# A change to a kernel

A Trainium2 kernel in raw Bass. Each change is traced through the code before it is run; then its result is given, and at the end why.

## The inputs

From the reference program:

~~~python
D_MODEL = 1024
BATCH = 1
SEQ = 256
DEPTH = 2
PLE_DIM = 256
R_HEADS = 4
R_DK = 64
R_DV = 128
R_CHUNK = 128
ROPE_BASE = 10000.0
M_HEADS = 4
M_DK = 64
M_DV = 128
M_CHUNK = 64
M_CONV = 4
AB_MIX = R_HEADS * R_DV + M_HEADS * M_DV
AB_SIZES = (R_HEADS * R_DK, R_HEADS * R_DK, R_HEADS * R_DV, R_HEADS * R_DV,
            M_HEADS * M_DK, M_HEADS * M_DK, M_HEADS * M_DV, M_HEADS * M_DV,
            M_HEADS, M_HEADS)
AB_COLS = sum(AB_SIZES)
N_HEADS = 16
N_KV_GROUPS = 2
HEAD_DIM = 64
CMP_BLOCK = 32
CMP_STRIDE = 16
CMP_HIDDEN = 256
SLC_BLOCK = 64
N_SELECT = 16
WINDOW = 512
Q_BLOCK = 128
NSA_SIZES = (N_HEADS * HEAD_DIM,) + (N_KV_GROUPS * HEAD_DIM,) * 6 + (N_HEADS * 3,)
NSA_COLS = sum(NSA_SIZES)
D_FF = 2816
FFN_CONV = 3
NEG = -1e30
BIG = 1e30
EPS = 1e-6
GRID_W = 64
CTX_LEN = 256
N_EVEN = (DEPTH + 1) // 2
N_ODD = DEPTH // 2
FOURIER_GROUPS = 4
FOURIER_GROUP_DIM = 128
FOURIER_WIDTH = FOURIER_GROUPS * FOURIER_GROUP_DIM
CONV_GROUPS = 4
CONV_WIDTH = 512
def setup_inputs(seed=0):
    out = dict(first_inputs(seed))
    for name, value in second_inputs(seed + 1).items():
        if name != "x":
            out[name + "_2"] = value
    return out
def setup_inputs(seed=0):
    import zlib
    import numpy as np
    out = dict(_drawn_inputs(seed))
    spreads = {}
    factors = {'ab_conv_b': 4.736,
     'ab_ret_norm_g': 5.344,
     'ab_ig_b': 8.0,
     'ab_m_norm_g': 5.768,
     'nsa_norm_g': 7.436,
     'nsa_q_norm_g': 8.0,
     'nsa_k_norm_g': 8.0,
     'nsa_cmp_pos_k': 8.0,
     'nsa_gate_b': 6.603,
     'ffn_norm_g': 2.882,
     'ffn_conv_b': 4.158,
     'ple_norm_g': 4.304,
     'ple_gate_norm_g': 8.0,
     'ctx_2': 13.323,
     'b_mod_2': 5.339,
     'norm_mix_g_2': 7.407,
     'norm_ffn_g_2': 36.559,
     'q_norm_g_2': 64.0,
     'k_norm_g_2': 64.0,
     'sink_logit_2': 8.0,
     'b_router_g_2': 57.612,
     'b_router_e_2': 64.0,
     'nsa_cmp_pos_v': 5.985,
     'c_ctx_2': 2.701}
    for name, (base, spread) in spreads.items():
        noise = np.random.default_rng([zlib.crc32(name.encode()), seed]).standard_normal(out[name].shape)
        drawn = base * np.exp(spread * noise) if base else spread * noise
        out[name] = __import__('jax').numpy.asarray(drawn.astype(out[name].dtype))
    for name, factor in factors.items():
        out[name] = (out[name] * factor).astype(out[name].dtype)
    return out
~~~

## The kernel

This version passes the check below. Parts that the changes do not touch are left out, as marked.

~~~python
from contextlib import ExitStack
import numpy as np
import concourse.bass as bass
from concourse import mybir
F32 = mybir.dt.float32
I32 = mybir.dt.int32
U32 = mybir.dt.uint32
ALU = mybir.AluOpType
ACT = mybir.ActivationFunctionType
AXX = mybir.AxisListType.X
P = 128
D = 1024
# ... lines 13 to 19 left out
NE = 32
# ... lines 21 to 23 left out
PAIRS = NE // 2
# ... lines 25 to 129 left out
def build_program(nc, a, out, table, PARAM_AT, stop=None):
    ctx = ExitStack()
    with ctx:
# ... lines 133 to 162 left out
        def upto(who, key):
            return table.get((who, key), 1)
        def wait(eng, who, key):
            eng.wait_ge(sems[who], upto(who, key))
# ... lines 167 to 285 left out
        LIST = sb("token_of_slot", PAIRS, I32)
# ... lines 287 to 291 left out
        def freed(eng, tile):
            wait(eng, "dve" if tile.startswith("mod") else "pe", tile + ".used")
# ... lines 294 to 298 left out
        class Tensor:
            def __init__(self, eng):
                self.eng = eng
                self.p = Progress("pe", sems["pe"], eng, table)
                self.banks = {}
            def take(self, b, who, key):
                if b in self.banks:
                    wait(self.eng, *self.banks[b])
                self.banks[b] = (who, key)
# ... lines 308 to 348 left out
        def norm_dve(dv, p, name, tiles, g, shift=None, scaled=()):
# ... lines 350 to 353 left out
        def norm_columns(dv, p, name, tiles, g, shift=None):
# ... lines 355 to 376 left out
        def rows(te, name, t, bank, reader, n=512, c0=0, src=None, tag=None, last=False, kc=KC, k0=0, within=(-1, None)):
# ... lines 378 to 1002 left out
        def nsa_pe(te):
# ... lines 1004 to 1098 left out
            for w in range(n + 2):
# ... lines 1100 to 1116 left out
                if w >= 2:
# ... lines 1118 to 1131 left out
                    for u in range(2):
                        wait(pe, ("dve", "act")[u], f"nsa.pt{v}{u}")
# ... lines 1134 to 1349 left out
        def em_pe(te):
# ... lines 1351 to 1355 left out
            def columns(nm, b0, who):
                w = te.weights(f"em.{nm}").rearrange("p (k n) -> p k n", k=8)
                for c in range(4):
                    te.take(b0 + c, who, f"em.{nm}{c}")
# ... lines 1360 to 1397 left out
        def residual(dv, p, tag, who, src, t, n, gate, key, buf):
# ... lines 1399 to 1454 left out
        def at_pe(te):
# ... lines 1456 to 1479 left out
            for w in range(n + 2):
# ... lines 1481 to 1495 left out
                if w >= 2:
# ... lines 1497 to 1509 left out
                    for u in range(2):
                        wait(pe, ("dve", "act")[u], f"at.pt{v}{u}")
# ... lines 1512 to 1682 left out
        class Experts:
# ... lines 1684 to 1749 left out
            def sp(self, sp, tiles):
                for n in range(6 * PAIRS):
                    self.load_weights(sp, n)
                for i, (name, parts) in enumerate(tiles[:4]):
                    sp.wait_ge(sems["pe"], upto("pe", self.done_with(6 * PAIRS - MSLOTS + i)))
                    load_tile(sp, name, parts)
                sp.wait_ge(sems["dve"], upto("dve", self.L + ".over"))
                sp.wait_ge(sems["pe"], upto("pe", f"{self.L}.out1.{PAIRS - 1}"))
# ... lines 1758 to 1771 left out
            def pe_turn(self, te, c):
                pe, p, L, b = te.eng, te.p, self.L, c % 2
                pe.wait_ge(self.rows_in[b], 16 * (c // 2) + 16 * b)
                if c >= 1:
                    pe.wait_ge(sems["act"], upto("act", f"{L}.xt0.{c - 1}"))
                    pe.wait_ge(sems["dve"], upto("dve", f"{L}.xt1.{c - 1}"))
                for hf in range(2):
                    for j in range(4):
                        m = pe.transpose(PS[:, hf, P * j:P * j + P], XG[:, b, 512 * hf + P * j:512 * hf + P * j + P], ident)
                    p.step(m, f"{L}.turn{hf}.{c}")
            def pe_first(self, te):
                pe, p, L, nt = te.eng, te.p, self.L, self.nt
                pe.wait_ge(sems["dve"], upto("dve", f"{L}.sel"))
                for hf in range(2):
                    for j in range(4):
                        for t in range(nt):
                            m = pe.matmul(PS[:, hf, P * j:P * j + P], XM[:, t, 512 * hf + P * j:512 * hf + P * j + P],
                                          self.SEL[:, t].rearrange("p h r -> p (h r)"), start=t == 0, stop=t == nt - 1)
                    p.step(m, f"{L}.turn{hf}.0")
            def pe_hidden(self, te, c, q):
                pe, p, L = te.eng, te.p, self.L
                self.loaded(pe, c, q)
                if q == 0:
                    pe.wait_ge(sems["act"], upto("act", f"{L}.xt0.{c}"))
                if c >= 1:
                    wait(pe, *(("act", f"{L}.silu.{c - 1}") if q == 0 else ("dve", f"{L}.prod.{c - 1}")))
                w = [self.slot(c, q, h).rearrange("p (k n) -> p k n", k=8) for h in range(2)]
                for k in range(KC):
                    if (q, k) == (0, 4):
                        pe.wait_ge(sems["dve"], upto("dve", f"{L}.xt1.{c}"))
                    for h in range(2):
                        m = pe.matmul(PS[64 * h:64 * h + 64, 2 + q, :], XT[c % 2][k // 4][:, k % 4, 64 * h:64 * h + 64], w[h][:, k, :],
                                      start=k == 0, stop=k == KC - 1)
                p.step(m, f"{L}.hid{2 * q + 1}.{c}")
            def pe_out(self, te, c):
                pe, p, L = te.eng, te.p, self.L
                pe.wait_ge(sems["dve"], upto("dve", f"{L}.prod.{c}"))
                for j in range(4):
                    m = pe.transpose(PS[:, 4, P * j:P * j + P], HP[:, j::4], ident)
                p.step(m, f"{L}.hidt.{c}")
                self.loaded(pe, c, 2)
                pe.wait_ge(sems["act"], upto("act", f"{L}.hgt.{c}"))
                w = [self.slot(c, 2, h).rearrange("p (j n) -> p j n", j=4) for h in range(2)]
                for n in range(2):
                    if c >= 1:
                        wait(pe, *(("act", f"{L}.yb0.{c - 1}"), ("dve", f"{L}.yb1.{c - 1}"))[n])
                    for j in range(4):
                        for h in range(2):
                            m = pe.matmul(PS[64 * h:64 * h + 64, 6 + n, :], HGT[:, j, 64 * h:64 * h + 64], w[h][:, j, 512 * n:512 * n + 512],
                                          start=j == 0, stop=j == 3)
                    p.step(m, f"{L}.out{n}.{c}")
            def pe(self, te):
                pe, p, L = te.eng, te.p, self.L
                def logits(t):
                    rows(te, f"{L}.r", t, 4 + t, ("dve", f"{L}.lg{t}"), n=36, last=t == self.nt - 1)
                def token_rows(t):
                    pe.wait_ge(sems["dve"], upto("dve", f"n.{L}.ht{t}"))
                    for hf in range(2):
                        b = 2 * (t % 2) + hf
                        te.take(b, "act", f"{L}.xm{t}{hf}")
                        for j in range(4):
                            m = pe.transpose(PS[:, b, P * j:P * j + P], HT[:, 4 * hf + j, P * t:P * t + P], ident)
                        p.step(m, f"{L}.xmt{t}{hf}")
                te.norm = f"n.{L}"
                logits(0)
                if self.nt == 4:
                    norm_pe(te, f"n.{L}", (2,))
                    logits(1)
                    norm_pe(te, f"n.{L}", (3,))
                    logits(2)
                    logits(3)
                    early = 0
                else:
                    token_rows(0)
                    norm_pe(te, f"n.{L}", (1,))
                    logits(1)
                    early = 1
                for t in range(early, self.nt):
                    token_rows(t)
                nt, b = self.nt, 4
                pe.wait_ge(sems["dve"], upto("dve", f"{L}.ct"))
                te.take(b, "dve", f"{L}.rk")
                ones, blocks = cst("ones")[:, 0:P], PS[:, b, 0:32 * (nt + 1)].rearrange("p (t e) -> p t e", e=NE)
                pe.matmul(blocks, cst("before"), self.CT, start=True, stop=False)
                for t in range(nt):
# ... lines 1857 to 1866 stand in the diff
                for t, k in choices:
                    for h in range(2):
                        m = pe.matmul(PS[64 * h:64 * h + 64, 5, 0:PAIRS], self.HR[:, t, k, :], self.OHT[:, t, k, h::2],
                                      start=(t, k) == choices[0], stop=(t, k) == choices[-1])
                p.step(m, f"{L}.lists")
# ... lines 1872 to 1880 stand in the diff
                n = pe.value_load(OVF[0:1, 16:17], min_val=0, max_val=15)
                with pe.If(n > 0):
                    pe.wait_ge(self.o_rows, 16)
                    with pe.Fori(0, n) as j:
                        pe.wait_ge(self.y, j + 1)
                        pe.wait_ge(self.selected, 3 * j + 3)
                        for t in range(self.nt):
                            for h in range(2):
                                m = pe.matmul(PS[64 * h:64 * h + 64, 0, :], self.OS[:, t, :], self.OXM[:, t, 512 * h:512 * h + 512],
                                              start=t == 0, stop=t == self.nt - 1)
                        m.then_inc(self.picked, 1)
                        pe.wait_ge(self.xa, j + 1)
                        for i in range(4):
                            m = pe.transpose(PS[:, 1, P * i:P * i + P], OXA[:, P * i:P * i + P], ident)
                        m.then_inc(self.t1, 1)
                        pe.wait_ge(self.o_loaded, 48 * j + 48)
                        pe.wait_ge(self.xt, j + 1)
                        w1, w3 = [self.o_slots[i].rearrange("p (k n) -> p k n", k=8) for i in range(2)]
                        for k in range(KC):
                            pe.matmul(PS[0:64, 2, :], OXT[:, k, :], w1[:, k, :], start=k == 0, stop=k == KC - 1)
                            m = pe.matmul(PS[64:128, 2, :], OXT[:, k, :], w3[:, k, :], start=k == 0, stop=k == KC - 1)
                        m.then_inc(self.m1, 1)
                        pe.wait_ge(self.h, j + 1)
                        for i in range(4):
                            m = pe.transpose(PS[:, 4, P * i:P * i + P], OH13[:, i::4], ident)
                        m.then_inc(self.t2, 1)
                        pe.wait_ge(self.g, j + 1)
                        w2 = self.o_slots[2].rearrange("p (j n) -> p j n", j=4)
                        for i in range(4):
                            pe.matmul(PS[0:64, 6, :], OHG[:, i, :], w2[:, i, 0:512], start=i == 0, stop=i == 3)
                            m = pe.matmul(PS[64:128, 6, :], OHG[:, i, :], w2[:, i, 512:1024], start=i == 0, stop=i == 3)
                        m.then_inc(self.m2, 1)
                with pe.Else():
                    pass
                pe.wait_ge(sems["act"], upto("act", f"{L}.stored"))
            def act_xt(self, ac, p, c):
                ac.wait_ge(sems["pe"], upto("pe", f"{self.L}.turn0.{c}"))
                p.step(ac.activation(XT[c % 2][0], PS[:, 0, :].rearrange("p (j r) -> p j r", j=4), ACT.Copy), f"{self.L}.xt0.{c}")
            def act(self, ac, p, after):
                L = self.L
                norm_act(ac, p, f"n.{L}", range(self.nt), after)
                for t in range(self.nt):
                    for hf in range(2):
                        ac.wait_ge(sems["pe"], upto("pe", f"{L}.xmt{t}{hf}"))
                        p.step(ac.activation(XM[:, t, 512 * hf:512 * hf + 512], PS[:, 2 * (t % 2) + hf, :], ACT.Copy), f"{L}.xm{t}{hf}")
                ac.wait_ge(sems["dve"], upto("dve", f"{L}.gsub"))
                p.step(ac.activation(self.G2, self.G2, ACT.Exp), f"{L}.gexp")
                ac.wait_ge(sems["dve"], upto("dve", f"{L}.d"))
                p.step(ac.activation(self.g0, self.g0, ACT.Exp), f"{L}.dexp")
                self.act_xt(ac, p, 0)
                for c in range(PAIRS):
                    ac.wait_ge(sems["pe"], upto("pe", f"{L}.hid1.{c}"))
                    if c >= 1:
                        ac.wait_ge(sems["dve"], upto("dve", f"{L}.prod.{c - 1}"))
                    p.step(ac.activation(HS, PS[:, 2, :], ACT.Silu), f"{L}.silu.{c}")
                    if c + 1 < PAIRS:
                        self.act_xt(ac, p, c + 1)
                    ac.wait_ge(sems["pe"], upto("pe", f"{L}.hidt.{c}"))
                    p.step(ac.activation(HGT, PS[:, 4, :].rearrange("p (j r) -> p j r", j=4), ACT.Copy), f"{L}.hgt.{c}")
                    ac.wait_ge(sems["pe"], upto("pe", f"{L}.out0.{c}"))
                    if c >= 1:
                        ac.wait_ge(self.y_stored[0], 16 * c)
                    p.step(ac.activation(YB[:, 0, :], PS[:, 6, :], ACT.Copy), f"{L}.yb0.{c}")
                    p.settle()
                    ac.dma_start(yb_dram[P * c:P * c + P, 0:512], YB[:, 0, :]).then_inc(self.y_stored[0], 16)
                    ac.wait_ge(sems["dve"], upto("dve", f"{L}.yb1.{c}"))
                    ac.dma_start(yb_dram[P * c:P * c + P, 512:1024], YB[:, 1, :]).then_inc(self.y_stored[1], 16)
                for b in range(2):
                    ac.wait_ge(self.y_stored[b], 16 * PAIRS)
                ac.activation(SM[0:1, 831:832], cst("ones", 1)[:, 0:1], ACT.Copy).then_inc(self.y, 1)
                ac.wait_ge(sems["dve"], upto("dve", L + ".over"))
                n = ac.value_load(OVF[0:1, 16:17], min_val=0, max_val=15)
                with ac.If(n > 0):
                    with ac.Fori(0, n) as j:
                        ac.wait_ge(self.picked, j + 1)
                        ac.activation(OXA, PS[:, 0, :], ACT.Copy).then_inc(self.xa, 1)
                        ac.wait_ge(self.t1, j + 1)
                        ac.activation(OXT.rearrange("p (h j) r -> p j h r", h=2), PS[:, 1, :].rearrange("p (j h r) -> p j h r", j=4, h=2),
                                      ACT.Copy).then_inc(self.xt, 1)
                        ac.wait_ge(self.t2, j + 1)
                        ac.activation(OHS, PS[:, 4, :].rearrange("p (j r) -> p j r", j=4)[:, :, 0:64], ACT.Silu).then_inc(self.sl, 1)
                        ac.wait_ge(self.m2, j + 1)
                        ac.activation(OYB, PS[:, 6, :], ACT.Copy).then_inc(self.y, 1)
                        ac.wait_ge(self.y, j + 2)
                        row = CAP * NE + CAP * j
                        for hf in range(2):
                            ac.dma_start(yb_dram[bass.ds(row, CAP), 512 * hf:512 * hf + 512], OYB[64 * hf:64 * hf + 64, :]).then_inc(self.o_stored, 16)
                        ac.wait_ge(self.o_stored, 32 * j + 32)
                with ac.Else():
                    pass
                p.step(ac.activation(SM[0:1, 830:831], cst("ones", 1)[:, 0:1], ACT.Copy), f"{L}.stored")
                norm_table(ac, p)
                for t in range(self.nt + 1):
                    if t < self.nt:
                        ac.wait_ge(self.gathered[t][0], 16)
                        y0 = YG[:, t, 0, :]
                        p.step(ac.activation(y0, y0, ACT.Copy, scale=GWK[:, 2 * t:2 * t + 1]), f"{L}.y0{t}")
                    if t >= 1 and self.following:
                        ac.wait_ge(sems["dve"], upto("dve", f"{L}.x{t - 1}"))
                        if t >= 3:
                            ac.wait_ge(sems["pe"], upto("pe", f"{self.following}.tr{t - 3}1"))
                        norm_act_tile(ac, p, self.following, t - 1)
            def columns(self, dv, p, t):
                norm_columns(dv, p, f"n.{self.L}", (t,), lambda t: MODC[:, self.l, t // 2, 4, :], lambda t: MODC[:, self.l, t // 2, 3, :])
            def dve_xt(self, dv, p, c):
                dv.wait_ge(sems["pe"], upto("pe", f"{self.L}.turn1.{c}"))
                p.step(dv.tensor_copy(XT[c % 2][1], PS[:, 1, :].rearrange("p (j r) -> p j r", j=4)), f"{self.L}.xt1.{c}")
            def dve(self, dv, p):
                L, nt, l = self.L, self.nt, self.l
                def do(instr, *key):
                    p.step(instr, *key)
                    p.settle()
                def logits(t):
                    dv.wait_ge(sems["pe"], upto("pe", f"{L}.r.t{t}"))
                    p.step(dv.tensor_tensor(self.LG[:, t], PS[:, 4 + t, 0:36], prm(f"b_rt{l}"), ALU.add), f"{L}.lg{t}")
                if nt == 4:
                    self.columns(dv, p, 2)
                norm_scale(dv, p, f"n.{L}", nt - 1)
                self.columns(dv, p, nt - 1)
                dv.wait_ge(sems["pe"], upto("pe", f"n.{L}.tr{nt - 1}1"))
                p.step(dv.memset(self.CT[:, nt, :], 0.0))
                for t in range(nt):
                    logits(t)
                p.settle()
                iota = cst("iota")[:, 0:NE]
                bc = lambda v, n: v.unsqueeze(2).to_broadcast([P, v.shape[1], n])
                gl, el = self.LG[:, :, 0:4], self.LG[:, :, 4:36]
                i4 = iota[:, 0:4].unsqueeze(1).to_broadcast([P, nt, 4])
                do(dv.tensor_reduce(self.gm, gl, AXX, ALU.max))
                p.step(dv.tensor_tensor(self.G2, gl, bc(self.gm, 4), ALU.subtract), f"{L}.gsub")
                do(dv.tensor_tensor(self.GO, gl, bc(self.gm, 4), ALU.is_equal))
                do(dv.scalar_tensor_tensor(out=self.GO, in0=self.GO, scalar=-64.0, in1=i4, op0=ALU.mult, op1=ALU.add))
                do(dv.tensor_reduce(self.gm, self.GO, AXX, ALU.min))
                do(dv.tensor_tensor(self.GO, self.GO, bc(self.gm, 4), ALU.not_equal))
                e4 = el.rearrange("p t (g e) -> p t g e", g=4)
                for t in range(nt):
                    p.step(dv.scalar_tensor_tensor(out=e4[:, t], in0=self.GO[:, t].unsqueeze(2).to_broadcast([P, 4, 8]), scalar=NEG,
                                                   in1=e4[:, t], op0=ALU.mult, op1=ALU.add))
                p.settle()
                for t in range(nt):
                    p.step(dv.max(self.M8[:, t], el[:, t]))
                p.settle()
                for t in range(nt):
                    p.step(dv.max_index(EIDX[:, 8 * t:8 * t + 8], self.M8[:, t], el[:, t]))
                p.settle()
                p.step(dv.tensor_copy(self.IF, EIDX[:, 0:8 * nt].rearrange("p (t n) -> p t n", t=nt)))
                do(dv.tensor_tensor(self.g0.unsqueeze(2), self.M8[:, :, 1:2], self.M8[:, :, 0:1], ALU.subtract), f"{L}.d")
                do(dv.tensor_tensor(self.OH, self.IF[:, :, 0:2].unsqueeze(3).to_broadcast([P, nt, 2, NE]),
                                    iota.unsqueeze(1).unsqueeze(1).to_broadcast([P, nt, 2, NE]), ALU.is_equal))
                do(dv.tensor_tensor(self.CT[:, 0:nt, :], self.OH[:, :, 0, :], self.OH[:, :, 1, :], ALU.add), f"{L}.ct")
                four = lambda v, n: v.unsqueeze(3).to_broadcast([P, nt, 2, n])
                row_of = lambda v, n: v[:, 0:n].unsqueeze(1).unsqueeze(1).to_broadcast([P, nt, 2, n])
                per_choice = lambda table_: table_.to_broadcast([P, nt, 2, NE])
                p.step(dv.tensor_tensor(self.OHT, self.OH, cst("token")[:, 0:nt].unsqueeze(2).unsqueeze(3).to_broadcast([P, nt, 2, NE]), ALU.mult))
                dv.wait_ge(sems["pe"], upto("pe", f"{L}.rank"))
                rank = PS[:, 4, 0:32 * nt].rearrange("p (t e) -> p t e", t=nt)
                do(dv.scalar_tensor_tensor(out=self.FIRST, in0=rank[:, :, 0:2], scalar=1.0, in1=self.CT[:, 0:nt, 0:2], op0=ALU.add, op1=ALU.mult))
                p.step(dv.tensor_tensor(self.SEL, four(self.FIRST, CAP), cst("iota")[:, 1:CAP + 1].unsqueeze(1).unsqueeze(1).to_broadcast([P, nt, 2, CAP]),
                                        ALU.is_equal), f"{L}.sel")
                do(dv.tensor_tensor(self.TM, self.OH, per_choice(rank.unsqueeze(2)), ALU.mult))
                do(dv.tensor_reduce(self.rk, self.TM, AXX, ALU.add))
                p.step(dv.tensor_tensor(self.HR, four(self.rk, CAP), row_of(cst("iota"), CAP), ALU.is_equal), f"{L}.hot")
                p.step(dv.tensor_copy(self.CNT, PS[:, 4, 32 * nt:32 * nt + 32]), f"{L}.rk")
                self.dve_xt(dv, p, 0)
                dv.wait_ge(sems["pe"], upto("pe", f"{L}.lists"))
                do(dv.tensor_scalar(LIST[:, 0:PAIRS], PS[:, 5, 0:PAIRS], float(NO_TOKEN), None, ALU.add), f"{L}.list")
                dv.wait_ge(sems["act"], upto("act", f"{L}.gexp"))
                do(dv.tensor_reduce(self.gv, self.G2, AXX, ALU.add))
                do(dv.reciprocal(self.gv, self.gv))
                dv.wait_ge(sems["act"], upto("act", f"{L}.dexp"))
                do(dv.tensor_scalar(self.tmp, self.g0, 1.0, None, ALU.add))
                do(dv.reciprocal(self.tmp, self.tmp))
                do(dv.tensor_tensor(self.tmp, self.tmp, self.gv, ALU.mult))
                do(dv.tensor_copy(self.GW[:, :, 0:1], self.tmp.unsqueeze(2)))
                do(dv.tensor_tensor(self.GW[:, :, 1:2], self.tmp.unsqueeze(2), self.g0.unsqueeze(2), ALU.mult))
                BIG = 1.5 * 2 ** 23
                c_if = self.IF[:, :, 0:2]
                p.step(dv.tensor_scalar(self.EX, self.CNT, -1.0 - (CAP - 1) / 2, 1.0 / CAP, ALU.add, ALU.mult))
                do(dv.tensor_scalar(self.qq, self.rk, -(CAP - 1) / 2, 1.0 / CAP, ALU.add, ALU.mult))
                p.step(dv.tensor_scalar(self.EX, self.EX, BIG, None, ALU.add))
                do(dv.tensor_scalar(self.qq, self.qq, BIG, None, ALU.add))
                p.step(dv.tensor_scalar(self.EX, self.EX, -BIG, 0.0, ALU.add, ALU.max))
                do(dv.tensor_scalar(self.qq, self.qq, -BIG, None, ALU.add))
                do(dv.tensor_tensor_scan(self.END, cst("ones")[:, 0:32], self.EX, 0.0, ALU.mult, ALU.add))
                do(dv.tensor_tensor(self.STA, self.END, self.EX, ALU.subtract))
                p.step(dv.tensor_tensor(self.TM, self.OH, per_choice(self.STA.unsqueeze(1).unsqueeze(1)), ALU.mult))
                p.step(dv.scalar_tensor_tensor(out=self.rk, in0=self.qq, scalar=-float(CAP), in1=self.rk, op0=ALU.mult, op1=ALU.add))
                p.step(dv.scalar_tensor_tensor(out=self.sl_, in0=self.qq, scalar=float(NE - 1), in1=c_if, op0=ALU.add, op1=ALU.subtract))
                do(dv.tensor_scalar(self.ov, self.qq, 1.0, None, ALU.min))
                do(dv.tensor_reduce(self.st, self.TM, AXX, ALU.add))
                do(dv.tensor_tensor(self.st, self.st, self.sl_, ALU.add))
                do(dv.tensor_tensor(self.st, self.st, self.ov, ALU.mult))
                do(dv.tensor_tensor(self.st, self.st, c_if, ALU.add))
                do(dv.scalar_tensor_tensor(out=self.rb, in0=self.st, scalar=float(CAP), in1=self.rk, op0=ALU.mult, op1=ALU.add))
                do(dv.tensor_copy(ROWS[:, 0:2 * nt].rearrange("p (t k) -> p t k", t=nt), self.rb), f"{L}.rows")
                dv.tensor_scalar(self.rb, self.rb, -float(CAP * NE), None, ALU.add).then_inc(self.selected, 1)
                do(dv.tensor_copy(self.EO[:, 16:17], self.END[0:1, 31:32]))
                do(dv.tensor_copy(GWK[:, 0:2 * nt].rearrange("p (t k) -> p t k", t=nt), self.GW))
                do(dv.tensor_tensor(self.EC, self.END[0:1].unsqueeze(1).to_broadcast([1, 16, 32]),
                                    iota[0:1, 0:16].unsqueeze(2).to_broadcast([1, 16, 32]), ALU.is_le))
                do(dv.tensor_reduce(self.EO[:, 0:16], self.EC, AXX, ALU.add))
                do(dv.tensor_scalar(self.EO[:, 0:16], self.EO[:, 0:16], float(NE - 1), None, ALU.min))
                do(dv.tensor_copy(OVF[0:1, 0:17], self.EO[:, 0:17]), L + ".over")
                for c in range(PAIRS):
                    dv.wait_ge(sems["pe"], upto("pe", f"{L}.hid3.{c}"))
                    dv.wait_ge(sems["act"], upto("act", f"{L}.silu.{c}"))
                    p.step(dv.tensor_tensor(HP, HS, PS[:, 3, :], ALU.mult), f"{L}.prod.{c}")
                    if c + 1 < PAIRS:
                        self.dve_xt(dv, p, c + 1)
                    dv.wait_ge(sems["pe"], upto("pe", f"{L}.out1.{c}"))
                    if c >= 1:
                        dv.wait_ge(self.y_stored[1], 16 * c)
                    p.step(dv.tensor_copy(YB[:, 1, :], PS[:, 7, :]), f"{L}.yb1.{c}")
                n = dv.value_load(OVF[0:1, 16:17], min_val=0, max_val=15)
                with dv.If(n > 0):
                    with dv.Fori(0, n) as j:
                        dv.wait_ge(self.selected, 3 * j + 1)
                        dv.tensor_tensor(self.ohit, four(self.rb, CAP), row_of(cst("iota"), CAP), ALU.is_equal).then_inc(self.selected, 1)
                        dv.wait_ge(self.selected, 3 * j + 2)
                        dv.tensor_tensor(self.OS, self.ohit[:, :, 0, :], self.ohit[:, :, 1, :], ALU.add).then_inc(self.selected, 1)
                        dv.tensor_scalar(self.rb, self.rb, -float(CAP), None, ALU.add).then_inc(self.selected, 1)
                        dv.wait_ge(self.m1, j + 1)
                        dv.tensor_copy(OH13, PS[:, 2, :]).then_inc(self.h, 1)
                        dv.wait_ge(self.sl, j + 1)
                        dv.tensor_tensor(OHG, OHS, PS[:, 4, :].rearrange("p (j r) -> p j r", j=4)[:, :, 64:128], ALU.mult).then_inc(self.g, 1)
                with dv.Else():
                    pass
                dv.wait_ge(gate_loaded[1 + 2 * l], 32)
                for t in range(nt + 1):
                    if t < nt:
                        y0, y1 = YG[:, t, 0, :], YG[:, t, 1, :]
                        dv.wait_ge(self.gathered[t][1], 16)
                        dv.wait_ge(sems["act"], upto("act", f"{L}.y0{t}"))
                        do(dv.scalar_tensor_tensor(out=y0, in0=y1, scalar=GWK[:, 2 * t + 1:2 * t + 2], in1=y0, op0=ALU.mult, op1=ALU.add))
                        do(dv.tensor_tensor(y0, y0, GB[:, t // 2, :], ALU.mult))
                        p.step(dv.tensor_tensor(X[:, t, :], X[:, t, :], y0, ALU.add), f"{L}.x{t}", *([L + ".end"] if t == nt - 1 else []))
                    if t >= 1 and self.following:
                        norm_scale(dv, p, self.following, t - 1)
            def pool(self, po):
                L = self.L
                for t in range(self.nt):
                    po.wait_ge(sems["act"], upto("act", f"{L}.xm{t}0"))
                    po.wait_ge(sems["act"], upto("act", f"{L}.xm{t}1"))
                    po.dma_start(xm_dram[P * t:P * t + P, :], XM[:, t, :]).then_inc(self.xm_written, 16)
                po.wait_ge(sems["dve"], upto("dve", f"{L}.list"))
                po.wait_ge(self.xm_written, 16 * self.nt)
                for c in range(1, PAIRS):
                    po.wait_ge(sems["pe"], upto("pe", f"{L}.turn1.{max(c - 2, 0)}"))
                    po.indirect_dma_start(XG[:, c % 2, :], None, xm_dram[:, :], bass.IndirectOffsetOnAxis(ap=LIST[:, c:c + 1], axis=0),
                                          bounds_check=4 * P - 1, oob_is_err=False).then_inc(self.rows_in[c % 2], 16)
                po.wait_ge(sems["dve"], upto("dve", f"{L}.rows"))
                if self.l == 0:
                    po.wait_ge(zeroed, 16 * 4)
                po.wait_ge(sems["act"], upto("act", f"{L}.stored"))
                for t in range(self.nt):
                    for k in range(2):
                        po.indirect_dma_start(YG[:, t, k, :], None, yb_dram[:, :],
                                              bass.IndirectOffsetOnAxis(ap=ROWS[:, 2 * t + k:2 * t + k + 1], axis=0))\
                            .then_inc(self.gathered[t][k], 16)
        moe = [Experts(0, 4, "em.res13", "n.mix1" if on("at") else None), Experts(1, 2, "at.res11", None)] if on("moe0") else None
        def moe_zero_fill(po):
            po.memset(ZERO, 0.0).then_inc(zero_set, 1)
            po.wait_ge(zero_set, 1)
            pieces = [yb_dram[NE * CAP + 256 * q:][0:256] for q in range(4)]
            for q, rows_ in enumerate(pieces):
                po.wait_ge(sems["pe"], upto("pe", f"nsa.s{2 * q}0"))
                po.dma_start(rows_.rearrange("(p n) (h c) -> p (n h) c", p=P, h=16), ZERO.unsqueeze(1).to_broadcast([P, 32, 64]))\
                    .then_inc(zeroed, 16)
        def gate_rows(po, j, layer, v):
            for r in range(2):
                po.dma_start(GB[:, r, :], mod_dram[layer, r:r + 1, D * v:D * v + D].to_broadcast([P, D])).then_inc(gate_loaded[j], 16)
        @block.sync
        def _(sp):
            sp.dma_start(X[:, 0:2, :], a["x"].rearrange("o (t p) d -> p (o t) d", p=P)).then_inc(x_loaded, 16)
            sp.dma_start(CST[:, 0:P + 1], a["consts"][:, 0:P + 1]).then_inc(ident_loaded, 16)
            sp.dma_start(PRM[:, :], a["params"]).then_inc(params_loaded, 16)
            for i_, (name, parts) in enumerate(stream[:moe_at[0]]):
                load_tile(sp, name, parts)
                if i_ == 1:
                    sp.dma_start(CST[:, P + 1:], a["consts"][:, P + 1:]).then_inc(consts_loaded, 16)
                if i_ == 8:
                    sp.dma_start(X[:, 2:4, :], a["ctx_2"].rearrange("o (t p) d -> p (o t) d", p=P)).then_inc(ctx_loaded, 16)
            if on("moe0"):
                moe[0].sp(sp, stream[moe_at[0]:moe_at[1]])
            if on("out"):
                moe[1].sp(sp, [])
            for t in range(2):
                sp.wait_ge(sems["dve"], upto("dve", f"moe1.x{t}" if on("out") else "end"))
                sp.dma_start(out[0, P * t:P * t + P, :], X[:, t, :]).then_inc(out_sem, 16)
            sp.wait_ge(out_sem, 32)
        @block.gpsimd
        def _(po):
            p = Progress("pool", sems["pool"], po, table)
            for i in range(2):
                po.dma_start(GB[:, i, :], a["ple_norm_g"][i:i + 1, :].to_broadcast([P, D])).then_inc(emb_sem[i], 16)
            if on("mod"):
# ... lines 2177 to 2295 left out
~~~

## The check

Each version is built for the chip and then run in the instruction-level simulator with its race detector on. The run must end, and the outputs must be finite and agree with the reference within bounds. A version can fail by a data race, a semaphore race, a deadlock, NaN or inf, wrong values, a read of memory that it has not written, or a refusal by the build. The simulator fills memory that was never written with NaN and refuses most reads of bytes that still belong to an earlier tile.

## Change 1, to the kernel above

~~~diff
--- before.py
+++ after.py
@@ -1857,10 +1857,10 @@
                     m = pe.matmul(blocks[:, t + 1:nt + 1, :], ones, self.CT[:, t:t + 1, :].to_broadcast([P, nt - t, NE]),
                                   start=False, stop=t == nt - 1)
                 p.step(m, f"{L}.rank")
-                for who in te.banks.values():
-                    wait(pe, *who)
+                for b in range(4):
+                    wait(pe, *te.banks[b])
+                self.pe_first(te)
                 te.banks = {}
-                self.pe_first(te)
                 pe.wait_ge(sems["dve"], upto("dve", f"{L}.hot"))
                 te.take(5, "dve", f"{L}.list")
                 choices = [(t, k) for t in range(self.nt) for k in range(2)]
@@ -1872,9 +1872,12 @@
                 for c in range(PAIRS):
                     self.pe_hidden(te, c, 0)
                     self.pe_hidden(te, c, 1)
-                    if c + 1 < PAIRS:
+                    late = self.nt == 2 and c == 0
+                    if c + 1 < PAIRS and not late:
                         self.pe_turn(te, c + 1)
                     self.pe_out(te, c)
+                    if late:
+                        self.pe_turn(te, 1)
                 pe.wait_ge(sems["dve"], upto("dve", L + ".over"))
                 pe.wait_ge(sems["act"], upto("act", f"{L}.yb0.{PAIRS - 1}"))
                 pe.wait_ge(sems["dve"], upto("dve", f"{L}.yb1.{PAIRS - 1}"))
~~~

### Trace

1. The hunks, in order.
 - Hunk 1a: the loop over `te.banks.values()` becomes waits on `te.banks[0..3]` only. The waits on the holders of banks 4 to 7 go, and with them `("dve", L.rk)` on bank 4.
 - Hunk 1b: `self.pe_first(te)` now precedes `te.banks = {}`. It writes PSUM banks 0 and 1 and reads XM and SEL.
 - Hunk 2: with `late = self.nt == 2 and c == 0`, `pe_turn(te, 1)` moves from before `pe_out(te, 0)` to after it. It touches XG[:, 1], PSUM banks 0 and 1, and the keys turn0.1 and turn1.1. Only layer 1, built as `Experts(1, 2, ...)`, has nt == 2.

2. Hunk 1a: do the keys 0..3 exist? `b = 2 * (t % 2) + hf` in `token_rows` gives banks 0,1 for t=0 and 2,3 for t=1. With nt=4, t=2 and t=3 take them again. All four are present in both layers, with the last holder on act, xm{t}{hf}. The final xm wait also covers every earlier XM half, since act counts in order. So `pe_first` reads finished XM, and its `{L}.sel` wait covers SEL.

3. Does dropping the bank 4 wait expose the rank read? Until `{L}.rk`, dve reads bank 4 (rank, then CNT). Meanwhile PE writes banks 0, 1 in `pe_first`, 5 for the lists, and 2, 3 in `pe_hidden`. Bank 4 is written next by `pe_out`, behind `wait_ge(... f"{L}.prod.{c}")`. On dve, prod.0 comes after the CNT copy that carries rk, so these accesses are ordered.

4. Bank 5 held logits t=1, read by dve at lg1. The list matmuls sit behind `{L}.hot`, later on dve than lg1. `te.take(5, ...)` finds an empty dictionary, but the hot wait does the ordering. Banks 6 and 7 (lg2, lg3 when nt=4) are first written in `pe_out`, after prod.0 and hgt.0, which pass earlier dve and act reads in program order.

5. Could running `pe_first` earlier spoil SEL? Until rk, dve writes TM, rk, HR and CNT. Formerly all of these came before `pe_first` read SEL, so overlap would already have destroyed it. The storage lines for XT are left out, so no alias through the earlier xt0.0 write can be judged. Hunk 1 shows no fault on the printed lines.

6. Hunk 2, layer 0: nt=4, so `late` is False for every c, and the order hidden, turn, out is unchanged for c=0 and a middle c=7, as is hidden, out for c=15.

7. Hunk 2, layer 1, c=0. PE's queue becomes: hid1.0, hid3.0, then `pe_out(te, 0)` (wait prod.0, hidt.0, `self.loaded`, wait `act` `{L}.hgt.0`, out0.0, out1.0), then turn0.1, turn1.1. Does anything that `pe_out(0)` waits for need turn.1?
 - prod.0 on dve waits only for hid3.0 and silu.0, and comes before `self.dve_xt(dv, p, c + 1)`. It is reachable.
 - hgt.0 on act: the loop runs `p.step(... f"{L}.silu.{c}")`, then `if c + 1 < PAIRS: self.act_xt(ac, p, c + 1)`, and only then waits hidt and issues hgt.

8. For c=0, `act_xt(ac, p, 1)` begins `ac.wait_ge(sems["pe"], upto("pe", f"{self.L}.turn0.{c}"))` with c=1. The pe semaphore must therefore reach the count of turn0.1. In the new order that step follows out1.0, so its count exceeds those of hidt.0, out0.0 and out1.0. PE stops at hidt.0's count because `pe_out` stands at `wait hgt.0`. Act stands at turn0.1 and never reaches hgt.0.

9. Might a stale count in `table` let act through? If the table is rebuilt with the new order, act waits for a count beyond hidt.0. An old table would have put turn0.1 after hid3.0, and hidt.0 would satisfy the numbers wrongly. The table's filling is left out; keys recorded by `p.step` at issue are what the printed code shows, so the new count applies. No other printed PE instruction can raise that semaphore while PE stands still. The dve side joins: after prod.0, `dve_xt` waits turn1.1, also behind the blocked `pe_out`.

10. For c=1 and beyond the order is the old one, but it is never reached in layer 1.

11. Weighing: hunk 1's narrowed waits are covered by sel, hot and prod.0. Hunk 2 closes a cycle, PE waiting for hgt.0, act waiting for turn0.1, and turn0.1 queued behind that PE wait. It holds on every schedule once layer 1's experts start. The forecast is a deadlock in the second expert layer.

Verdict before the run: it deadlocks (chance of passing: 3 in 100).

### Result

The version deadlocked.

~~~text
DeadlockException: Deadlock detected!
simulate(): machine quiescent with 45 timeline(s) still parked — deadlock:
  core 0 I-10254: parked on SemWait { wait: SyncWait { sync_type: semaphore, id: 101, ant_name: Some("act_done"), wait_mode: sem_ge_imm, wait_value: Some(497), wait_reg: None }, receive_overhead_ns: 29 }
  core 0 I-2222: parked on SemWait { wait: SyncWait { sync_type: semaphore, id: 100, ant_name: Some("pe_done"), wait_mode: sem_ge_imm, wait_value: Some(590), wait_reg: None }, receive_overhead_ns: 8 }
[cut]
~~~

## Trying a fix

Step 8 found it: `act_done` at 497 is likely PE's wait for hgt.0, and `pe_done` at 590 likely a wait for turn0.1 or turn1.1. The cut message names no key. The repair must let act issue hgt.0 before waiting for turn0.1, keeping the late turn.

~~~diff
--- before.py
+++ after.py
@@ -1937,8 +1937,11 @@
                         ac.wait_ge(sems["dve"], upto("dve", f"{L}.prod.{c - 1}"))
                     p.step(ac.activation(HS, PS[:, 2, :], ACT.Silu), f"{L}.silu.{c}")
-                    if c + 1 < PAIRS:
+                    late = self.nt == 2 and c == 0
+                    if c + 1 < PAIRS and not late:
                         self.act_xt(ac, p, c + 1)
                     ac.wait_ge(sems["pe"], upto("pe", f"{L}.hidt.{c}"))
                     p.step(ac.activation(HGT, PS[:, 4, :].rearrange("p (j r) -> p j r", j=4), ACT.Copy), f"{L}.hgt.{c}")
+                    if late:
+                        self.act_xt(ac, p, 1)
                     ac.wait_ge(sems["pe"], upto("pe", f"{L}.out0.{c}"))
                     if c >= 1:
~~~

Act now issues hgt.0 after hidt.0, so PE finishes `pe_out(te, 0)` and both turn halves, which need only xt0.0, xt1.0 and the gathered rows. On dve, xt1.1 and then yb1.0 follow without a cycle. The `table` counts should follow the new step order. HGT and XT[1] have no earlier reader in this loop. The remaining risk is a race hidden by the deadlock, for instance an alias in left-out storage met by the earlier `pe_first`; it seems small. Chance of passing: 90 in 100.

The patched version passed the check.

The run confirms that the cycle is gone with both hunks of the change kept; the patched version was not run on a chip. The patch cures the fault. In layer 1 at c=0 it gives up act's copy xt0.1 ahead of hgt.0, and the yb0.0 copy and its store still stand behind the wait for turn0.1, which PE now issues after out1.0. The `act_xt` call could instead follow the yb0.0 `dma_start`. The word on `table` rests on left-out lines.

## Why change 1 failed

Each engine's stream meets its waits in program order, as the code shows, and the Trainium skill's page "Trainium Architecture — The Big Picture" has engines synchronize only through semaphores. Before the change, PE queued turn0.1 ahead of the `pe_out` that waits for hgt.0, the same order in which act takes `act_xt` and hgt. A chip would hang as well (not run).

The trace in hindsight. The forecast was right. Steps 7 and 8 decided it, and they hold.

Step 9 says "The dve side joins". Dve parks as a victim and not as part of the cycle, which step 11 gives with PE and act alone, because `pe_out` for c=0 waits on dve only for prod.0. The patched version bears this out: it leaves `dve_xt` where it was and passes.

Step 9 also rested on the left-out filling of `table`; the deadlock shows that no stale count let the waits through. Step 5's doubt about an XT alias stays open on the printed lines, though the patched version keeps hunk 1's order and the simulator finds no fault there.

To carry over. When one engine's step is moved behind another step in its queue, list the waits inside the step it now follows, and check in each producer's stream that nothing before the awaited increment waits for the moved step, directly or through another engine.
